# A change to a kernel

A Trainium2 kernel in Tile. Each change is traced through the code before it is run; then its result is given, and at the end why.

## The inputs

From the reference program:

~~~python
D_MODEL = 1024
BATCH = 1
SEQ = 256
DEPTH = 1
ATT_HEAD_DIM = 128
ATT_HEADS = 8
ATT_WIDTH = ATT_HEADS * ATT_HEAD_DIM
MOBA_BLOCK = 256
MOBA_TOPK = 3
MOBA_QCHUNK = 64
REL_BUCKETS = 32
REL_MAX_DIST = 2048
MLSTM_HEADS = 4
MLSTM_WIDTH = D_MODEL
MLSTM_HEAD_DIM = MLSTM_WIDTH // MLSTM_HEADS
MLSTM_CHUNK = 64
QKV_BLOCK = 4
CONV_WIDTH = 4
MIX_WIDTH = ATT_WIDTH + MLSTM_WIDTH
IN_COLS = 4 * ATT_WIDTH + 2 * MLSTM_WIDTH
RMS_EPS = 1e-6
LN_EPS = 1e-5
kernel_name = "hymba_moba_mlstm_sandwich"
_first_inputs = setup_inputs
_narrow_inputs = setup_inputs
~~~

The reference program's inputs, by name, type and shape:

~~~text
x: float32 [1, 256, 1024]
rel_bias: float32 [32, 8]
g_pre: float32 [1, 1024]
g_post: float32 [1, 1024]
w_in: float32 [1, 1024, 6144]
conv_w: float32 [1, 4, 1024]
conv_b: float32 [1, 1024]
wq_m: float32 [1, 256, 4, 4]
wk_m: float32 [1, 256, 4, 4]
wv_m: float32 [1, 256, 4, 4]
w_if: float32 [1, 3072, 8]
b_if: float32 [1, 8]
mh_norm: float32 [1, 1024]
skip: float32 [1, 1024]
w_out: float32 [1, 2048, 1024]
~~~

## The kernel

This version passes the check below.

~~~python
import math
from contextlib import ExitStack
import numpy as np
import concourse.bass as bass
import concourse.tile as tile
from concourse import mybir
from concourse._compat import with_exitstack
F32 = mybir.dt.float32
F32R = mybir.dt.float32r
AF = mybir.ActivationFunctionType
OP = mybir.AluOpType
PSUM = bass.MemoryType.PSUM
DRAM = bass.MemoryType.DRAM
P = 128
D = 1024
S = 256
KT = D // P
AH = 8
MH = 4
EH = 256
ROW = 6 * D
NEG = -1.0e30
REL_BUCKETS = 32
REL_MAX_DIST = 2048
RMS_EPS = 1e-6
LN_EPS = 1e-5
WAKE = 5
WAKE2 = 3
VWAIT = 1
GATES = 6
HEADS = 13
HSTEP = 2
ASTEP = 3
def dram(ap, offset, dims):
    return bass.AP(tensor=ap.tensor, offset=ap.offset + offset, ap=[list(d) for d in dims])
@with_exitstack
def hybrid_layer(ctx, tc, x, rel_bias, g_pre, g_post, w_in, conv_w, conv_b, wq_m, wk_m, wv_m,
                 w_if, b_if, mh_norm, skip, w_out, onehot, out):
    nc = tc.nc
    pe, act, dve, pool = nc.tensor, nc.scalar, nc.vector, nc.gpsimd
    cst = ctx.enter_context(tc.tile_pool(name="cst", bufs=1))
    wts = ctx.enter_context(tc.tile_pool(name="wts", bufs=3))
    wrk = ctx.enter_context(tc.tile_pool(name="wrk", bufs=2))
    psm = ctx.enter_context(tc.tile_pool(name="psm", bufs=8, space=PSUM))
    drm = ctx.enter_context(tc.tile_pool(name="drm", bufs=1, space=DRAM))
    ctx.enter_context(tc.manual_schedule())
    def bank(name):
        return psm.tile([P, 512], F32, tag="bank", name=name)
    def raw_tile(name):
        return wts.tile([P, 2048], F32, tag="raw", name=name, bufs=4)
    def half_kb(name, n):
        return wrk.tile([P, n], F32, tag="kb2", name=name, bufs=6)
    chunks = [("m", c, 4 * D + 256 * c) for c in range(4)]
    chunks += [("g", c, 3 * D + 256 * c) for c in range(4)]
    for pr in range(4):
        if pr == 3:
            chunks += [("z", c, 5 * D + 256 * c) for c in range(4)]
        chunks += [(kind, pr, base + 256 * pr) for kind, base in (("q", 0), ("k", D), ("v", 2 * D))]
    NIN = len(chunks)
    NALL = NIN + 8
    raws, his, los = {}, {}, {}
    def load(n, parts=1, only=None):
        if n >= NALL:
            return
        if n not in raws:
            raws[n] = raw_tile("raw%d" % n)
        r = raws[n]
        if n < NIN:
            r = r.rearrange("p (k c) -> p k c", c=256)
            w = KT // parts
            for i in only or range(parts):
                nc.sync.dma_start(r[:, i * w:(i + 1) * w, :],
                                  dram(w_in, i * w * P * ROW + chunks[n][2],
                                       [[ROW, P], [P * ROW, w], [1, 256]]))
        else:
            nc.sync.dma_start(r.rearrange("p (k c) -> p k c", c=D),
                              dram(w_out, order[n - NIN] * P * D, [[D, P], [P * D, 2], [1, D]]))
    def split_hi(n, i, parts=2):
        if n >= NALL:
            return
        if i == 0:
            his[n] = wts.tile([P, 2048], F32R, tag="hi", name="hi%d" % n)
        w = 2048 // parts
        sl = slice(i * w, (i + 1) * w)
        act.copy(his[n][:, sl], raws[n][:, sl])
    def split_lo(n, i, parts=2):
        if n >= NALL or n < 0:
            return
        if i == 0:
            los[n] = wts.tile([P, 2048], F32R, tag="lo", name="lo%d" % n)
        w = 2048 // parts
        sl = slice(i * w, (i + 1) * w)
        dve.tensor_tensor(los[n][:, sl], raws[n][:, sl], his[n][:, sl].bitcast(F32), OP.subtract)
    order = [8, 10, 12, 14, 0, 2, 4, 6]
    big = ctx.enter_context(tc.tile_pool(name="big", bufs=1))
    vecs = cst.tile([64, P], F32, name="vecs")
    xin = raw_tile("xin").rearrange("p (t d) -> p t d", d=D)
    nc.gpsimd.dma_start(vecs[0:8, :], dram(g_pre, 0, [[P, 8], [1, P]]))
    def load_x(c):
        for t in range(2):
            nc.sync.dma_start(xin[:, t, c * 512:(c + 1) * 512],
                              dram(x, t * P * D + c * 512, [[D, P], [1, 512]]))
    load_x(0)
    load(0, parts=4, only=(0, 1))
    load_x(1)
    load(0, parts=4, only=(2, 3))
    load(1, parts=2)
    ones = cst.tile([P, 256], F32, name="ones")
    dve.memset(ones, 1.0)
    ident = cst.tile([P, P], F32, name="ident")
    pool.affine_select(ident, ones[:, 0:P], pattern=[[1, P]], compare_op=OP.is_equal, fill=0.0,
                       base=0, channel_multiplier=-1)
    nhalf = cst.tile([P, 2], F32, name="nhalf")
    pool.memset(nhalf, -0.5)
    wake = wrk.tile([P, 2], F32, name="wake")
    act.activation(wake, ones[:, 0:2], AF.Silu)
    def stay_awake(n):
        wk = bank("wake")
        for _ in range(n):
            pe.matmul(wk[:, 0:P], ones[:, 0:P], ones[:, 0:P], start=True, stop=True)
    stay_awake(WAKE)
    cols = cst.tile([P, 64], F32, name="cols")
    hhi = cst.tile([P, KT, S], F32R, name="hhi")
    hlo = cst.tile([P, KT, S], F32R, name="hlo")
    xc = big.tile([P, KT, S], F32, name="xc")
    hp = {}
    def turn(k0):
        for k in range(k0, k0 + 4):
            hp[k] = bank("hp")
        for t in range(2):
            for k in range(k0, k0 + 4):
                pe.transpose(hp[k][:, t * P:(t + 1) * P], xin[:, t, k * P:(k + 1) * P], ident)
        if k0 == 0:
            vp = bank("vp")
            pe.transpose(vp[:, 0:8], vecs[0:8, :], ident[0:8, 0:8])
            dve.tensor_copy(cols[:, 0:8], vp[:, 0:8])
        for k in range(k0, k0 + 4):
            act.activation(hhi[:, k, :], hp[k][:, 0:S], AF.Copy, scale=cols[:, k:k + 1])
            dve.scalar_tensor_tensor(hlo[:, k, :], hp[k][:, 0:S], cols[:, k:k + 1],
                                     hhi[:, k, :].bitcast(F32), op0=OP.mult, op1=OP.subtract)
            if k % 2 == 1:
                split_hi(0, k // 2, parts=4)
                split_lo(0, k // 2, parts=4)
    rcol = cst.tile([P, 2], F32, name="rcol")
    rbc = cst.tile([P, S], F32, name="rbc")
    def rms_sums():
        junk = xc.rearrange("p a b -> p (a b)")
        ss = wrk.tile([P, 2], F32, name="ss")
        act.activation(junk[:, 0:D], xin[:, 0, :], AF.Square, accum_out=ss[:, 0:1])
        dve.scalar_tensor_tensor(junk[:, D:], xin[:, 1, :], 1.0, xin[:, 1, :], op0=OP.mult,
                                 op1=OP.mult, accum_out=ss[:, 1:2])
        return ss
    def rms_root(ss):
        dve.tensor_scalar(ss, ss, 1.0 / D, RMS_EPS, op0=OP.mult, op1=OP.add)
        pool.tensor_tensor(rcol, ss, nhalf, OP.pow)
    def rms_diag():
        dg = half_kb("dg", S)
        for t in range(2):
            dve.tensor_scalar(dg[:, t * P:(t + 1) * P], ident, rcol[:, t:t + 1], None, op0=OP.mult)
        return dg
    def rms_spread(dg):
        rp = bank("rp")
        pe.matmul(rp[:, 0:S], ones[:, 0:P], dg, start=True, stop=True)
        dve.tensor_copy(rbc, rp[:, 0:S])
    wgt = cst.tile([P, 16, 32], F32, name="wgt")
    sel = cst.tile([P, 8], F32, name="sel")
    bif = cst.tile([MH, 2], F32, name="bif")
    bd = big.tile([P, 16, P], F32R, tag="ym0", name="bd").bitcast(F32)
    bda, bdv = bd[:, 0:8, :], bd[:, 8:16, :]
    bias = cst.tile([P, AH, S], F32, name="bias")
    xm = big.tile([P, KT, S + 3], F32, tag="xm", name="xm")
    qp = big.tile([P, KT, S], F32, name="qp")
    v1 = big.tile([P, 2, MH, EH + 1], F32, tag="v1", name="v1")
    tmp = big.tile([P, KT, S], F32, tag="ym1", name="tmp").rearrange("p a b -> p (a b)")
    wb = cst.tile([P, 3, 8, 4], F32, name="wb")
    wk32 = tmp[0:32, 0:128].rearrange("p (t n) -> p t n", n=16)
    wif32 = tmp[0:32, 128:896].rearrange("p (t n) -> p t n", n=32)
    relm = cst.tile([REL_BUCKETS + 1, AH], F32, name="relm")
    oneh = tmp[0:REL_BUCKETS + 1, 896:1280]
    blk = cst.tile([P, 32], F32, name="blk")
    blt = cst.tile([32, P], F32, name="blt")
    def setup_early():
        pool.affine_select(blk, ones[:, 0:32], pattern=[[-4, 32]], compare_op=OP.is_ge, fill=0.0,
                           base=0, channel_multiplier=1)
        pool.affine_select(blk, blk, pattern=[[4, 32]], compare_op=OP.is_ge, fill=0.0,
                           base=3, channel_multiplier=-1)
        pool.affine_select(blt, ones[0:32, 0:P], pattern=[[1, P]], compare_op=OP.is_ge, fill=0.0,
                           base=0, channel_multiplier=-4)
        pool.affine_select(blt, blt, pattern=[[-1, P]], compare_op=OP.is_ge, fill=0.0,
                           base=3, channel_multiplier=4)
        pool.memset(xm[:, :, 0:3], 0.0)
        pool.memset(v1[:, :, :, EH:EH + 1], 1.0)
        pool.memset(relm[REL_BUCKETS:REL_BUCKETS + 1, :], NEG)
    for o, v, n in ((8, conv_w, 32), (40, conv_b, 8), (48, mh_norm, 8), (56, skip, 8)):
        nc.sync.dma_start(vecs[o:o + n, :], dram(v, 0, [[P, n], [1, P]]))
    for i, w in enumerate((wq_m, wk_m, wv_m)):
        nc.sync.dma_start(wb[:, i], dram(w, 0, [[4, P], [512, 8], [1, 4]]))
    nc.sync.dma_start(wk32, dram(wk_m, 0, [[16, 32], [512, 8], [1, 16]]))
    load(2)
    nc.sync.dma_start(wif32, dram(w_if, 0, [[32, 32], [1024, 24], [1, 32]]))
    nc.sync.dma_start(bif, dram(b_if, 0, [[1, MH], [MH, 2]]))
    nc.sync.dma_start(relm[0:REL_BUCKETS, :], rel_bias)
    nc.sync.dma_start(oneh, onehot)
    def setup():
        pool.memset(wgt, 0.0)
        yield 1
        vp2 = bank("vp2")
        pe.transpose(vp2[:, 0:64], vecs, ident[0:64, 0:64])
        dve.tensor_copy(cols[:, 8:64], vp2[:, 8:64])
        dve.tensor_reduce(sel, ident.rearrange("p (j g) -> p g j", g=32)[:, 0:8, :],
                          axis=mybir.AxisListType.X, op=OP.add)
        yield 1
        kr = bank("kr")
        pe.matmul(kr[:, 0:128], blt, wk32.rearrange("p t n -> p (t n)"), start=True, stop=True)
        qk = half_kb("qk", 128).rearrange("p (t j o) -> p t j o", j=4, o=4)
        dve.tensor_tensor(qk, wb[:, 0].unsqueeze(2).to_broadcast([P, 8, 4, 4]),
                          kr[:, 0:128].rearrange("p (t j o) -> p t j o", j=4, o=4), OP.mult)
        aqk = cst.tile([P, 8, 4], F32, name="aqk")
        dve.tensor_reduce(aqk, qk, axis=mybir.AxisListType.X, op=OP.add)
        dve.tensor_scalar(aqk, aqk, EH ** -0.5, None, op0=OP.mult)
        for t in range(8):
            for dst, src in ((bda, aqk), (bdv, wb[:, 2])):
                pool.tensor_tensor(dst[:, t, :].rearrange("p (m j) -> p m j", j=4),
                                   src[:, t, :].unsqueeze(1).to_broadcast([P, 32, 4]),
                                   blk.unsqueeze(2).to_broadcast([P, 32, 4]), OP.mult)
        yield 1
        weff = tmp[:, 1664:1856].rearrange("p (i t g) -> p i t g", i=3, g=8)
        for i in range(3):
            wr = bank("wr")
            pe.matmul(wr[:, 0:256], blt, wif32[:, 8 * i:8 * i + 8, :].rearrange("p t n -> p (t n)"),
                      start=True, stop=True)
            wf = half_kb("wf", 256).rearrange("p (t g o) -> p t g o", g=8, o=4)
            dve.tensor_tensor(wf, wb[:, i].unsqueeze(2).to_broadcast([P, 8, 8, 4]),
                              wr[:, 0:256].rearrange("p (t o g) -> p t g o", g=8, o=4), OP.mult)
            dve.tensor_reduce(weff[:, i], wf, axis=mybir.AxisListType.X, op=OP.add)
            if i < 2:
                yield 1
        dve.tensor_tensor(wgt[:, 0:8, 0:8], weff[:, 0], weff[:, 1], OP.add)
        dve.tensor_copy(wgt[:, 8:16, 0:8], weff[:, 2])
        yield 1
        bp = bank("bp")
        pe.matmul(bp[0:AH, 0:384], relm, oneh, start=True, stop=True)
        brow = tmp[0:AH, 1280:1664]
        dve.tensor_copy(brow, bp[0:AH, 0:384])
        bdr = drm.tile([AH, 384], F32, name="bdr")
        nc.gpsimd.dma_start(bdr, brow)
        btp = drm.tile([AH, P, S], F32, name="btp")
        nc.gpsimd.dma_start(btp, dram(bdr, P - 1, [[384, AH], [-1, P], [1, S]]))
        nc.gpsimd.dma_start(bias, btp.rearrange("h p k -> p h k"))
    side = []
    def spawn(gen, at):
        side.append([at, gen])
    def run_side(slot):
        for item in list(side):
            if item[0] <= slot:
                wait = next(item[1], None)
                if wait is None:
                    side.remove(item)
                else:
                    item[0] = slot + wait
    ymh = yml = None
    dl = cst.tile([P, MH, 384], F32, name="dl")
    gc = cst.tile([P, 4, MH], F32, name="gc")
    u = qp
    def conv(c, ps):
        dve.tensor_tensor(xm[:, 2 * c:2 * c + 2, 3:], ps, rb2, OP.mult)
        yield 1
        cv = half_kb("cv", 512).rearrange("p (i n) -> p i n", n=S)
        for i in range(2):
            f = 2 * c + i
            act.activation(cv[:, i], xm[:, f, 0:S], AF.Copy, scale=cols[:, 8 + f:9 + f])
        yield 1
        for i in range(2):
            f = 2 * c + i
            for j in range(1, 4):
                dve.scalar_tensor_tensor(cv[:, i], xm[:, f, j:j + S],
                                         cols[:, 8 + 8 * j + f:9 + 8 * j + f], cv[:, i],
                                         op0=OP.mult, op1=OP.add)
            yield 1
            act.activation(xc[:, f, :], cv[:, i], AF.Silu, bias=cols[:, 40 + f:41 + f])
        yield VWAIT
        vps = bank("vps").rearrange("p (t n) -> p t n", n=EH)
        for t in range(2):
            for i in range(2):
                f = 2 * c + i
                pe.matmul(vps[:, t, i * P:(i + 1) * P], xm[:, f, 3 + t * P:3 + (t + 1) * P],
                          bdv[:, f, :], start=True, stop=True)
        dve.tensor_copy(v1[:, :, c, 0:EH], vps)
        yield 1
        qps = bank("qps").rearrange("p (a n) -> p a n", n=S)
        for i in range(2):
            pe.matmul(qps[:, i, :], bda[:, 2 * c + i, :], xc[:, 2 * c + i, :], start=True, stop=True)
        act.copy(qp[:, 2 * c:2 * c + 2, :], qps)
    def row(name):
        return cst.tile([MH, S], F32, name=name)
    def gates():
        gp = bank("gp")
        for n in range(16):
            g = n % 4
            rhs = xc[:, n, :] if n < 8 else xm[:, n - 8, 3:]
            pe.matmul(gp[32 * g:32 * g + 32, 0:S], wgt[:, n, :], rhs, start=n < 4, stop=n >= 12,
                      tile_position=(0, 32 * g))
        gsb = half_kb("gsb", S)
        act.copy(gsb, gp[:, 0:S])
        yield 1
        gif = bank("gif").rearrange("p (a n) -> p a n", n=S)
        for a in range(2):
            pe.matmul(gif[0:MH, a, :], sel[:, 4 * a:4 * a + 4], gsb, start=True, stop=True)
        fb, lf, fc, ar, mx, nm, gd = [row(n) for n in ("fb", "lf", "fc", "ar", "mx", "nm", "gd")]
        dve.tensor_scalar(fb, gif[0:MH, 1, :], bif[:, 1:2], None, op0=OP.add)
        dve.scalar_tensor_tensor(lf, fb, -1.0, fb, op0=OP.mult, op1=OP.min)
        yield 1
        act.activation(lf, lf, AF.Exp)
        act.activation(lf, lf, AF.Ln, bias=1.0)
        yield 1
        dve.scalar_tensor_tensor(lf, fb, 0.0, lf, op0=OP.min, op1=OP.subtract)
        dve.tensor_tensor_scan(fc, ones[0:MH, :], lf, 0.0, OP.mult, OP.add)
        dve.scalar_tensor_tensor(ar, gif[0:MH, 0, :], bif[:, 0:1], fc, op0=OP.add, op1=OP.subtract)
        dve.tensor_tensor_scan(mx, ones[0:MH, :], ar, 0.0, OP.mult, OP.max)
        dve.tensor_scalar(nm, mx, -1.0, None, op0=OP.mult)
        dve.tensor_tensor(fb, fc, mx, OP.add)
        yield 1
        act.activation(gd, fb, AF.Exp, scale=-1.0)
        mdr = drm.tile([MH, S], F32, name="mdr")
        nc.gpsimd.dma_start(mdr, nm)
        nc.gpsimd.dma_start(dl[:, :, 0:S], dram(mdr, 0, [[0, P], [S, MH], [1, S]]))
        nc.gpsimd.dma_start(dl[:, :, S:], dram(mdr, P, [[0, P], [S, MH], [1, P]]))
        for o in (0, S):
            pool.affine_select(dl[:, :, o:o + P], dl[:, :, o:o + P], pattern=[[0, MH], [1, P]],
                               compare_op=OP.is_ge, fill=NEG, base=0, channel_multiplier=-1)
        yield 1
        cp = bank("cp")
        for i, (src, t) in enumerate(((ar, 0), (ar, 1), (gd, 0), (gd, 1))):
            pe.transpose(cp[:, 4 * i:4 * i + 4], src[:, t * P:(t + 1) * P], ident[0:MH, 0:MH])
        dve.tensor_copy(gc, cp[:, 0:16].rearrange("p (a h) -> p a h", h=MH))
    def mlstm_head(h):
        act.activation(dl[:, h, 0:S], dl[:, h, 0:S], AF.Exp, bias=gc[:, 0, h:h + 1])
        act.activation(dl[:, h, S:], dl[:, h, S:], AF.Exp, bias=gc[:, 1, h:h + 1])
        yield 1
        sp = bank("sp")
        for i in range(2):
            f = 2 * h + i
            pe.matmul(sp[:, 0:S], xc[:, f, 0:P], qp[:, f, :], start=i == 0, stop=i == 1)
        for i in range(2):
            f = 2 * h + i
            pe.matmul(sp[:, S:384], xc[:, f, P:], qp[:, f, P:], start=i == 0, stop=i == 1)
        g = half_kb("gmat", 384)
        dve.tensor_tensor(g, sp[:, 0:384], dl[:, h, :], OP.mult)
        yield 1
        st = wrk.tile([P, 2, 6], F32, name="st")
        mv = wrk.tile([P, 2, 2], F32, name="mv")
        den = wrk.tile([P, 2], F32, name="den")
        nps = []
        for t in range(2):
            n = bank("nps")
            pe.matmul(n[:, 0:EH + 1], g[:, t * P:(t + 1) * P], v1[:, 0, h, :], start=True, stop=t == 0)
            if t:
                pe.matmul(n[:, 0:EH + 1], g[:, S:], v1[:, 1, h, :], start=False, stop=True)
            nps.append(n)
        for t in range(2):
            dve.bn_stats(st[:, t, :], nps[t][:, 0:EH])
            dve.tensor_copy(den[:, t:t + 1], nps[t][:, EH:EH + 1])
            dve.bn_aggr(mv[:, t, :], st[:, t, :])
        al = wrk.tile([P, 2], F32, name="al")
        dve.scalar_tensor_tensor(al, den, -1.0, gc[:, 2:4, h], op0=OP.mult, op1=OP.max)
        dve.tensor_tensor(al, al, den, OP.max)
        dve.scalar_tensor_tensor(al, al, LN_EPS, al, op0=OP.mult, op1=OP.mult)
        dve.tensor_tensor(al, al, mv[:, :, 1], OP.add)
        pool.tensor_tensor(al, al, nhalf, OP.pow)
        be = wrk.tile([P, 2], F32, name="be")
        dve.scalar_tensor_tensor(be, mv[:, :, 0], -1.0, al, op0=OP.mult, op1=OP.mult)
        yield 1
        hn = wrk.tile([P, 2, EH], F32, name="hn")
        for t in range(2):
            act.activation(hn[:, t, :], nps[t][:, 0:EH], AF.Identity, bias=be[:, t:t + 1],
                           scale=al[:, t:t + 1])
        for e in range(2):
            f = 2 * h + e
            pool.tensor_scalar(u[:, f, :], xc[:, f, :], cols[:, 56 + f:57 + f], None, op0=OP.mult)
        yield 1
        ht = bank("ht").rearrange("p (e n) -> p e n", n=S)
        for e in range(2):
            for t in range(2):
                pe.transpose(ht[:, e, t * P:(t + 1) * P], hn[:, t, e * P:(e + 1) * P], ident)
        for e in range(2):
            f = 2 * h + e
            dve.scalar_tensor_tensor(u[:, f, :], ht[:, e, :], cols[:, 48 + f:49 + f], u[:, f, :],
                                     op0=OP.mult, op1=OP.add)
    gs, yah = {}, {}
    yal = cst.tile([P, 8, S], F32R, name="yal")
    ym = {}
    gq = {}
    rb2 = rbc.unsqueeze(1).to_broadcast([P, 2, S])
    def attend(h):
        qt, kt, vn = [gq[h // 2][:, i] for i in range(3)]
        i = h % 2
        sp = bank("as")
        pe.matmul(sp[:, 0:S], qt[:, i, P:], kt[:, i, :], start=True, stop=True)
        pe.matmul(sp[:, S:384], qt[:, i, 0:P], kt[:, i, 0:P], start=True, stop=True)
        e = half_kb("ae", 384)
        mn = wrk.tile([P, 2], F32, name="amn")
        rs = wrk.tile([P, 2], F32, name="ars")
        parts = ((0, 0, S), (1, S, 384))
        for a, o, z in parts:
            dve.tensor_tensor_reduce(e[:, o:z], sp[:, o:z], bias[:, h, S - (z - o):], -1.0, 3.0e38,
                                     OP.add, OP.min, mn[:, a:a + 1])
        yield 1
        for a, o, z in parts:
            act.activation(e[:, o:z], e[:, o:z], AF.Exp, scale=-1.0, bias=mn[:, a:a + 1],
                           accum_out=rs[:, a:a + 1])
        yield 1
        dve.reciprocal(rs, rs)
        for a, o, z in parts:
            dve.tensor_scalar(e[:, o:z], e[:, o:z], rs[:, a:a + 1], None, op0=OP.mult)
        yield 1
        tp = bank("atp")
        for n, o in enumerate((S, 0, P)):
            pe.transpose(tp[:, n * P:(n + 1) * P], e[:, o:o + P], ident)
        pt = half_kb("apt", 384)
        act.copy(pt, tp[:, 0:384])
        yield 1
        op = bank("ao")
        pe.matmul(op[:, 0:S], vn[:, 0, i * P:(i + 1) * P], pt[:, 0:S], start=True, stop=False)
        pe.matmul(op[:, P:S], vn[:, 1, i * P:(i + 1) * P], pt[:, S:], start=False, stop=True)
        y = half_kb("ay", S)
        dve.tensor_tensor(y, op[:, 0:S], gs[h], OP.mult)
        yield 1
        yah[h] = big.tile([P, S], F32R, tag="ya%d" % h, name="yah")
        act.copy(yah[h], y)
        yield 1
        dve.tensor_tensor(yal[:, h, :], y, yah[h].bitcast(F32), OP.subtract)
    def gate_a(c, ps):
        g = half_kb("g", 512).rearrange("p (a n) -> p a n", n=S)
        dve.tensor_tensor(g, ps, rb2, OP.mult)
        yield 1
        for i in range(2):
            h = 2 * c + i
            gs[h] = big.tile([P, S], F32, tag="ya%d" % h, name="gs")
            act.activation(gs[h], g[:, i], AF.Silu)
    def gate_z(c, ps):
        if c == 0:
            ym["h"] = big.tile([P, 8, S], F32R, tag="ym1", name="ymh")
            ym["l"] = big.tile([P, 8, S], F32R, tag="ym0", name="yml")
        z = half_kb("zs", 512).rearrange("p (a n) -> p a n", n=S)
        dve.tensor_tensor(z, ps, rb2, OP.mult)
        yield 1
        act.activation(z, z, AF.Silu)
        f = slice(2 * c, 2 * c + 2)
        yield 1
        dve.tensor_tensor(z, z, u[:, f, :], OP.mult)
        yield 1
        act.copy(ym["h"][:, f, :], z)
        yield 1
        dve.tensor_tensor(ym["l"][:, f, :], z, ym["h"][:, f, :].bitcast(F32), OP.subtract)
    def evacuate(n, ps, slot):
        kind, c, _ = chunks[n]
        if kind == "m":
            spawn(conv(c, ps), slot)
            if c == 3:
                spawn(gates(), slot + GATES)
                for h in range(MH):
                    spawn(mlstm_head(h), slot + HEADS + HSTEP * h)
        elif kind == "z":
            spawn(gate_z(c, ps), slot)
        else:
            if kind == "g":
                spawn(gate_a(c, ps), slot)
            elif kind == "q":
                gq[c] = big.tile([P, 3, 2, S], F32, tag=("ym1", "xm", "v1", "xm")[c], name="qkv")
                dve.scalar_tensor_tensor(gq[c][:, 0], ps, P ** -0.5, rb2, op0=OP.mult, op1=OP.mult)
            elif kind == "k":
                dve.tensor_tensor(gq[c][:, 1], ps, rb2, OP.mult)
            else:
                for t in range(2):
                    act.activation(gq[c][:, 2, t], ps[:, t], AF.Copy, scale=rcol[:, t:t + 1])
                spawn(attend(2 * c), slot + 1)
                spawn(attend(2 * c + 1), slot + ASTEP)
    def project(ps, n, m, ks, first, last):
        hi = his[n].rearrange("p (k c) -> p k c", c=256)
        lo = los[n].rearrange("p (k c) -> p k c", c=256)
        pairs = ((hi, hhi), (hi, hlo), (lo, hhi))
        for j in ks:
            wt, ht = pairs[j]
            for k in range(KT):
                a, b = wt[:, k, m * P:(m + 1) * P], ht[:, k, :]
                if chunks[n][0] == "v":
                    a, b = ht[:, k, m * P:(m + 1) * P], wt[:, k, :]
                pe.matmul(ps[:, m, :], a, b, start=first and j == ks[0] and k == 0,
                          stop=last and j == ks[-1] and k == KT - 1, skip_group_check=n == 0)
    def project_first(ps, k0, j):
        hi = his[0].rearrange("p (k c) -> p k c", c=256)
        lo = los[0].rearrange("p (k c) -> p k c", c=256)
        wt, ht = ((hi, hhi), (hi, hlo), (lo, hhi))[j]
        for k in range(k0, k0 + 4):
            for i in range(2):
                pe.matmul(ps[:, i, :], wt[:, k, i * P:(i + 1) * P], ht[:, k, :],
                          start=k == 0 and i == 0 and j == 0, stop=k == 7 and i == 1 and j == 2,
                          skip_group_check=True)
    def split_next(n, m):
        split_hi(n + 2, m)
        if m == 0:
            if n > 0:
                split_lo(n + 1, 1)
        else:
            split_lo(n + 2, 0)
        if m == 0 and n > 0:
            load(n + 3)
    turn(0)
    stay_awake(WAKE2)
    turn(4)
    setup_early()
    slot = 0
    done = None
    for n in range(NIN):
        ps = bank("proj").rearrange("p (m n) -> p m n", n=S)
        for m in range(2):
            if n == 1 and m == 1:
                rms_spread(dg)
            if done is not None and (n, m) != (1, 0):
                evacuate(*done, slot)
                done = None
            run_side(slot)
            if n == 0:
                if m == 0:
                    for j in range(3):
                        project_first(ps, 0, j)
                    split_hi(1, 0)
                    split_hi(1, 1)
                    ss0 = rms_sums()
                    split_lo(1, 0)
                    rms_root(ss0)
                    split_lo(1, 1)
                    dg = rms_diag()
                    spawn(setup(), 1)
                    load(3)
                else:
                    for j in range(3):
                        project_first(ps, 4, j)
            else:
                project(ps, n, m, (0, 1, 2), True, True)
            split_next(n, m)
            slot += 1
        done = (n, ps)
    pieces = ((0, 0, 512), (0, 512, 512), (1, 0, 512), (1, 512, 256), (1, 768, 256))
    acc = []
    def multiply_out(j, p):
        n = NIN + j
        t, c, w = pieces[p]
        for i in range(2):
            f = (order[j] + i) % 8
            yh, yl = (yah[f], yal[:, f]) if order[j] < 8 else (ym["h"][:, f], ym["l"][:, f])
            for q, (yt, wt) in enumerate(((yh, his[n]), (yl, his[n]), (yh, los[n]))):
                pe.matmul(acc[p][:, 0:w], yt[:, t * P:(t + 1) * P], wt[:, i * D + c:i * D + c + w],
                          start=j == 0 and i == 0 and q == 0, stop=j == 7 and i == 1 and q == 2)
    steps = [(((j,), (0, 1)), ((j,), (2, 3, 4))) for j in range(6)]
    steps += [(((6,), (0, 1)), ((7,), (0, 1))), (((6, 7), (2,)), ((6, 7), (3, 4)))]
    xr = go = None
    def finish(p, first, last):
        t, c, w = pieces[p]
        a = acc[p][:, 0:w]
        sq = half_kb("sq", 512)
        act.activation(sq[:, 0:w], a, AF.Square, accum_out=ss[t][:, p:p + 1])
        if first:
            dve.tensor_scalar(ms[t], ss[t][:, p:p + 1], 1.0 / D, RMS_EPS, op0=OP.mult, op1=OP.add)
        else:
            dve.tensor_scalar(ms[t], ss[t][:, p:p + 1], 1.0 / D, ms[t], op0=OP.mult, op1=OP.add)
        dve.tensor_tensor(ob[:, t, c:c + w], a, go[:, c:c + w], OP.mult)
        if last:
            pool.tensor_tensor(ms[t], ms[t], nhalf[:, 0:1], OP.pow)
    def store(t, c, w, queue):
        o = ob[:, t, c:c + w]
        dve.scalar_tensor_tensor(o, o, ms[t], xr[:, t, c:c + w], op0=OP.mult, op1=OP.add)
        queue.dma_start(dram(out, t * P * D + c, [[D, P], [1, w]]), o)
    ss = [wrk.tile([P, 8], F32, name="oss") for _ in range(2)]
    ms = [wrk.tile([P, 1], F32, name="oms") for _ in range(2)]
    for j in range(8):
        for m in range(2):
            if done is not None:
                evacuate(*done, slot)
                done = None
            run_side(slot)
            if not acc:
                acc = [bank("acc%d" % p) for p in range(5)]
            js, ps = steps[j][m]
            for p in ps:
                for jj in js:
                    multiply_out(jj, p)
                if j == 7 and m == 0:
                    finish(0, True, False)
                    finish(1, False, True)
                    store(0, 0, 512, nc.sync)
                    store(0, 512, 512, nc.sync)
                elif j == 7:
                    finish(p - 1, p == 3, False)
            split_next(NIN + j, m)
            slot += 1
        if j == 3:
            xr = raw_tile("xr").rearrange("p (t d) -> p t d", d=D)
            nc.sync.dma_start(xr, dram(x, 0, [[D, P], [P * D, 2], [1, D]]))
            go = raw_tile("go")
            nc.sync.dma_start(go[:, 0:D], dram(g_post, 0, [[0, P], [1, D]]))
            ob = raw_tile("ob").rearrange("p (t d) -> p t d", d=D)
    assert not side
    finish(4, False, True)
    store(1, 0, 384, nc.sync)
    store(1, 384, 384, nc.scalar)
    store(1, 768, 256, nc.sync)
_INS = ["x", "rel_bias", "g_pre", "g_post", "w_in", "conv_w", "conv_b", "wq_m", "wk_m", "wv_m",
        "w_if", "b_if", "mh_norm", "skip", "w_out"]
_OUT = ((1, S, D), "float32")
def _distance_onehot():
    hot = np.zeros((REL_BUCKETS + 1, 384), np.float32)
    half = REL_BUCKETS // 2
    for j in range(384):
        n = 255 - j
        if n < 0:
            b = REL_BUCKETS
        elif n < half:
            b = n
        else:
            b = half + int(math.log(n / half) / math.log(REL_MAX_DIST / half) * (REL_BUCKETS - half))
            b = min(b, REL_BUCKETS - 1)
        hot[b, j] = 1.0
    return hot
def kernel(**inputs):
    import concourse.bacc as _bacc
    import concourse.tile as _tile
    from concourse.bass_utils import run_bass_kernel_spmd as _run
    nc = _bacc.Bacc("TRN2", target_bir_lowering=False, num_devices=1)
    arrays, args = {}, []
    for name in _INS:
        a = np.ascontiguousarray(inputs[name])
        arrays["in_%s_dram" % name] = a
        args.append(nc.dram_tensor("in_%s_dram" % name, a.shape, mybir.dt.from_np(a.dtype),
                                   kind="ExternalInput").ap())
    hot = _distance_onehot()
    arrays["in_onehot_dram"] = hot
    args.append(nc.dram_tensor("in_onehot_dram", hot.shape, F32, kind="ExternalInput").ap())
    args.append(nc.dram_tensor("out_0_dram", _OUT[0], F32, kind="ExternalOutput").ap())
    with _tile.TileContext(nc) as tc:
        hybrid_layer(tc, *args)
    r = _run(nc, [arrays], core_ids=[0])
    return r.results[0]["out_0_dram"]
~~~

## The check

Each version is built for the chip and then run in the instruction-level simulator with its race detector on. The run must end, and the outputs must be finite and agree with the reference within bounds. A version can fail by a data race, a semaphore race, a deadlock, NaN or inf, wrong values, a read of memory that it has not written, or a refusal by the build. The simulator fills memory that was never written with NaN and refuses most reads of bytes that still belong to an earlier tile. Tile gives a tile its slot at its first write; tiles of one tag take their slots in the order in which the code first writes them, while other ready work may be reordered; a deadlock over slots is found when the kernel is built.

## Change 1, to the kernel above

~~~diff
--- before.py
+++ after.py
@@ -27,10 +27,11 @@
 WAKE = 5
 WAKE2 = 3
 VWAIT = 1
-GATES = 6
-HEADS = 13
+CONV = (1, 2, 3, 4)
+GATES = 9
+HEADS = 17
 HSTEP = 2
-ASTEP = 3
+ASTEP = 2
 def dram(ap, offset, dims):
     return bass.AP(tensor=ap.tensor, offset=ap.offset + offset, ap=[list(d) for d in dims])
 @with_exitstack
@@ -59,16 +60,14 @@
     NIN = len(chunks)
     NALL = NIN + 8
     raws, his, los = {}, {}, {}
-    def load(n, parts=1, only=None):
+    def load(n, parts=1):
         if n >= NALL:
             return
-        if n not in raws:
-            raws[n] = raw_tile("raw%d" % n)
-        r = raws[n]
+        r = raws[n] = raw_tile("raw%d" % n)
         if n < NIN:
             r = r.rearrange("p (k c) -> p k c", c=256)
             w = KT // parts
-            for i in only or range(parts):
+            for i in range(parts):
                 nc.sync.dma_start(r[:, i * w:(i + 1) * w, :],
                                   dram(w_in, i * w * P * ROW + chunks[n][2],
                                        [[ROW, P], [P * ROW, w], [1, 256]]))
@@ -95,15 +94,14 @@
     big = ctx.enter_context(tc.tile_pool(name="big", bufs=1))
     vecs = cst.tile([64, P], F32, name="vecs")
     xin = raw_tile("xin").rearrange("p (t d) -> p t d", d=D)
-    nc.gpsimd.dma_start(vecs[0:8, :], dram(g_pre, 0, [[P, 8], [1, P]]))
+    nc.scalar.dma_start(vecs[0:8, :], dram(g_pre, 0, [[P, 8], [1, P]]))
     def load_x(c):
         for t in range(2):
             nc.sync.dma_start(xin[:, t, c * 512:(c + 1) * 512],
                               dram(x, t * P * D + c * 512, [[D, P], [1, 512]]))
     load_x(0)
-    load(0, parts=4, only=(0, 1))
     load_x(1)
-    load(0, parts=4, only=(2, 3))
+    load(0, parts=4)
     load(1, parts=2)
     ones = cst.tile([P, 256], F32, name="ones")
     dve.memset(ones, 1.0)
@@ -128,12 +126,12 @@
         for k in range(k0, k0 + 4):
             hp[k] = bank("hp")
         for t in range(2):
+            if k0 == 0 and t == 1:
+                vp = bank("vp")
+                pe.transpose(vp[:, 0:8], vecs[0:8, :], ident[0:8, 0:8])
+                dve.tensor_copy(cols[:, 0:8], vp[:, 0:8])
             for k in range(k0, k0 + 4):
                 pe.transpose(hp[k][:, t * P:(t + 1) * P], xin[:, t, k * P:(k + 1) * P], ident)
-        if k0 == 0:
-            vp = bank("vp")
-            pe.transpose(vp[:, 0:8], vecs[0:8, :], ident[0:8, 0:8])
-            dve.tensor_copy(cols[:, 0:8], vp[:, 0:8])
         for k in range(k0, k0 + 4):
             act.activation(hhi[:, k, :], hp[k][:, 0:S], AF.Copy, scale=cols[:, k:k + 1])
             dve.scalar_tensor_tensor(hlo[:, k, :], hp[k][:, 0:S], cols[:, k:k + 1],
@@ -146,9 +144,9 @@
     def rms_sums():
         junk = xc.rearrange("p a b -> p (a b)")
         ss = wrk.tile([P, 2], F32, name="ss")
-        act.activation(junk[:, 0:D], xin[:, 0, :], AF.Square, accum_out=ss[:, 0:1])
-        dve.scalar_tensor_tensor(junk[:, D:], xin[:, 1, :], 1.0, xin[:, 1, :], op0=OP.mult,
-                                 op1=OP.mult, accum_out=ss[:, 1:2])
+        for t in range(2):
+            act.activation(junk[:, t * D:(t + 1) * D], xin[:, t, :], AF.Square,
+                           accum_out=ss[:, t:t + 1])
         return ss
     def rms_root(ss):
         dve.tensor_scalar(ss, ss, 1.0 / D, RMS_EPS, op0=OP.mult, op1=OP.add)
@@ -264,7 +262,7 @@
     u = qp
     def conv(c, ps):
         dve.tensor_tensor(xm[:, 2 * c:2 * c + 2, 3:], ps, rb2, OP.mult)
-        yield 1
+        yield CONV[c]
         cv = half_kb("cv", 512).rearrange("p (i n) -> p i n", n=S)
         for i in range(2):
             f = 2 * c + i
@@ -439,7 +437,7 @@
             act.activation(gs[h], g[:, i], AF.Silu)
     def gate_z(c, ps):
         if c == 0:
-            ym["h"] = big.tile([P, 8, S], F32R, tag="ym1", name="ymh")
+            ym["h"] = big.tile([P, 8, S], F32R, tag="v1", name="ymh")
             ym["l"] = big.tile([P, 8, S], F32R, tag="ym0", name="yml")
         z = half_kb("zs", 512).rearrange("p (a n) -> p a n", n=S)
         dve.tensor_tensor(z, ps, rb2, OP.mult)
@@ -466,7 +464,7 @@
             if kind == "g":
                 spawn(gate_a(c, ps), slot)
             elif kind == "q":
-                gq[c] = big.tile([P, 3, 2, S], F32, tag=("ym1", "xm", "v1", "xm")[c], name="qkv")
+                gq[c] = big.tile([P, 3, 2, S], F32, tag=("ym1", "xm", "ym1", "xm")[c], name="qkv")
                 dve.scalar_tensor_tensor(gq[c][:, 0], ps, P ** -0.5, rb2, op0=OP.mult, op1=OP.mult)
             elif kind == "k":
                 dve.tensor_tensor(gq[c][:, 1], ps, rb2, OP.mult)
@@ -487,15 +485,15 @@
                     a, b = ht[:, k, m * P:(m + 1) * P], wt[:, k, :]
                 pe.matmul(ps[:, m, :], a, b, start=first and j == ks[0] and k == 0,
                           stop=last and j == ks[-1] and k == KT - 1, skip_group_check=n == 0)
-    def project_first(ps, k0, j):
+    def project_first(ps, k0):
         hi = his[0].rearrange("p (k c) -> p k c", c=256)
         lo = los[0].rearrange("p (k c) -> p k c", c=256)
-        wt, ht = ((hi, hhi), (hi, hlo), (lo, hhi))[j]
-        for k in range(k0, k0 + 4):
-            for i in range(2):
-                pe.matmul(ps[:, i, :], wt[:, k, i * P:(i + 1) * P], ht[:, k, :],
-                          start=k == 0 and i == 0 and j == 0, stop=k == 7 and i == 1 and j == 2,
-                          skip_group_check=True)
+        for j, (wt, ht) in enumerate(((hi, hhi), (hi, hlo), (lo, hhi))):
+            for k in range(k0, k0 + 2):
+                for i in range(2):
+                    pe.matmul(ps[:, i, :], wt[:, k, i * P:(i + 1) * P], ht[:, k, :],
+                              start=k == 0 and i == 0 and j == 0,
+                              stop=k == 7 and i == 1 and j == 2, skip_group_check=True)
     def split_next(n, m):
         split_hi(n + 2, m)
         if m == 0:
@@ -522,20 +520,20 @@
             run_side(slot)
             if n == 0:
                 if m == 0:
-                    for j in range(3):
-                        project_first(ps, 0, j)
+                    project_first(ps, 0)
+                    project_first(ps, 2)
                     split_hi(1, 0)
                     split_hi(1, 1)
                     ss0 = rms_sums()
                     split_lo(1, 0)
+                    split_lo(1, 1)
                     rms_root(ss0)
-                    split_lo(1, 1)
                     dg = rms_diag()
                     spawn(setup(), 1)
                     load(3)
                 else:
-                    for j in range(3):
-                        project_first(ps, 4, j)
+                    project_first(ps, 4)
+                    project_first(ps, 6)
             else:
                 project(ps, n, m, (0, 1, 2), True, True)
             split_next(n, m)
~~~

### Trace

1. The hunks in diff order.
 - Constants: `CONV = (1, 2, 3, 4)` is new, `GATES` 6→9, `HEADS` 13→17, `ASTEP` 3→2. These alter emission slots only.
 - `load` loses `only` and always makes a new raw tile.
 - The `vecs[0:8]` load moves from the gpsimd queue to the scalar queue. `load(0, parts=4)` becomes one call after `load_x(1)`.
 - `turn`: the `vp` bank and its copy to `cols[:, 0:8]` move between the two `t` passes.
 - `rms_sums`: both squares run on ACT, into `junk` (xc) and `ss`.
 - `conv`: the first yield becomes `CONV[c]`.
 - `ymh`: tag ym1→v1. `gq[2]`: tag v1→ym1.
 - `project_first`: two k per call and all three j inside; `split_lo(1, 1)` goes ahead of `rms_root`; the calls become 0, 2, 4, 6.

2. Slot calendar. Chunk order is m0-3 (n=0..3), g0-3 (4..7), q0 k0 v0 (8..10), q1 k1 v1 (11..13), q2 k2 v2 (14..16), z0-3 (17..20), q3 k3 v3 (21..23), so NIN=24. Chunk n is evacuated at slot 2n+2, except n=0 at slot 3, because `(n, m) != (1, 0)` delays it past `rms_spread`.

3. Does the later conv still feed the gates and heads in time? m3 starts at 8. With `CONV[3]`=4, cv is at 12, taps at 13 and 14, the second Silu at 15, vps/v1 at 16, qps/qp at 17. `gates()` starts at 8+9=17 and stands after conv(3) in `side`; it reads xc (done at 15) and xm (written at 8). Its segments are 17 to 22, with `dl` loaded at 21 and `gc` at 22. Heads start at 25, 27, 29, 31 and use dl, gc, qp, v1. Every producer is emitted first.

4. Tag v1. The v1 tile is last read by head 3 in `pe.matmul(n[:, 0:EH + 1], g[:, S:], v1[:, 1, h, :]`. Head 3's segments are 31 to 35 and this is its third, slot 33. `ymh` is created at 36 and first written by `act.copy(ym["h"][:, f, :], z)` at 39. Bytes: v1 is 2·4·257·4 = 8224, ymh 8192, so the slot does not grow. The write follows the release.

5. Tag ym1 now runs tmp, gq[0], gq[2]. Setup starts at slot 1 and its last segment, reading `brow` and `oneh`, is at 7; q0 writes gq[0] at 18. v0 is evacuated at 22; attend(0) begins at 23, attend(1) at 22+2=24. attend(1) reads `vn` in its fifth segment, slot 28. q2 is evacuated at 30. Does any reader of gq[0] come after 30? No; 28 is the last, a margin of two slots. gq[2] is read until attend(5)'s slot 40, and no later tile has that tag.

6. Tag xm: xm is last read by gates at 17, and gq[1] arrives at 24. gq[1]'s last read is attend(3) at 30+4=34; gq[3] arrives at 44. Tag ym0: bd is last read by qps at 17; `yml` is first written at 40. Both are clear.

7. kb2 has 6 slots; can the new overlap hold seven live tiles? cv lives 4-7, 6-9, 9-12, 12-15. The early extras are dg up to 3, qk at 3, wf at 4 to 6, then g from 10 and gsb at 17 to 18: at most about three live. For attend starting at s: ae s..s+3, apt s+3..s+4, ay s+4..s+6. At 27, gmat, apt0, ae1 enter; ay0 and apt1 join, so at most 5. Slot 40 is a peak: zs0, zs1, ay4, apt5 enter; attend(5) reads apt5, then writes ay5 (5); z2 adds zs2. Even counting apt5 as live that is six. zs0 ends in the same slot, ay4 at 41, and zs3 appears at 42 with zs1, zs2, ay5. No seventh tile exists.

8. Two-buffer `wrk` tags with `ASTEP` 2: `amn` lives s to s+1 and `ars` s+1 to s+2; partners sit one slot apart and the next pair six later, so two at most. Heads keep a step of two. The PSUM banks cross slots only as `proj` and the two `nps`; attend banks are consumed inside their own segment. In the output phase five acc banks are joined by single attend banks, within 8.

9. `project_first`. The start flag falls only on k=0, i=0, j=0. The Trainium skill (PSUM) states that a first matmul clears the written bits of the whole 2 KiB bank, and that a later one without the flag overwrites where the bit is clear. So i=1 at columns 256..511 overwrites first and adds afterwards. Calls 0, 2 cover k=0..3 at m=0 and 4, 6 cover 4..7 at m=1: 48 matmuls, each (j,k,i) once. The stop falls on k=7, i=1, j=2, the last issued. Operands for k≥4 come from `turn(4)`, emitted before the loop.

10. `turn(0)`: the `vp` transpose writes its own bank between passes, and `cols[:, 0:8]` is written before the first `scale=cols[:, k:k + 1]`. Live banks are wake, four hp and vp, fewer than 8. The `vecs` rows 0:8 arrive by a plain ACT-issued load; the Trainium skill (DMA) gives plain copies to SP or ACT. Rows 8:64 arrive separately before vp2 reads all 64.

11. `load`: is any n loaded twice, now that the guard is gone? Explicit calls are 0, 1, 2, 3; `load(n + 3)` runs only for n>0, giving 4 onward. Each once. Raw slots: xin, raw0, raw1, raw2 fill four; `load(3)` comes after `rms_sums` has read xin and after both splits of raw0. `only` has no caller left.

12. `rms_sums`: `junk[:, t * D:(t + 1) * D]` covers 0..1023 and 1024..2047 of 8·256 = 2048 elements; both `ss` columns are written before `rms_root`. xc is overwritten by conv later, before any read of it. `split_lo(1, 1)` needs his[1] part 1, written by `split_hi(1, 1)` above it.

13. Tail: gate_z(3) ends at 46; acc starts at 48 with f=0. v3 is evacuated at 48, attend(7) runs 50 to 56, and `yah[7]` is used from j=6, m=1 at slot 61. `side` is empty at the assert.

14. Forecast: no fault was met. The riskiest new access is q2's write into gq[0]'s former slot at 30; `ASTEP = 2` and the v0 evacuation at 22 put the last `vn` read at 28, which closes it. The kb2 peak of six is the next tightest, and it fits.

Verdict before the run: it passes the check (chance of passing: 91 in 100).

### Result

The version passed the check.

## Why change 1 passed

A near version deadlocked:

~~~text
DeadlockException: Deadlock detected!
Tile raw20_1716 (needed by I-1717, InstDMACopy from kernel.py::71) is waiting for a slot of tag 'raw' of pool 'wts' (bufs=4); all of that tag's slots are held by raw16_1255, raw17_1366, raw18_1486, raw19_1607.
Tile qkv_1441 (needed by I-1442, InstTensorScalarPtr from kernel.py::468) is waiting for a slot of tag 'v1' of pool 'big' (bufs=1); all of that tag's slots are held by v1_116.
If the tiles on a line above must be live at the same time, raise bufs= for their tag or give some of them another tag.
  line 638, in kernel: with _tile.TileContext(nc) as tc:
~~~

From that version to this one:

~~~diff
--- before.py
+++ after.py
@@ -32,5 +32,5 @@
 HEADS = 17
 HSTEP = 2
-ASTEP = 3
+ASTEP = 2
 def dram(ap, offset, dims):
     return bass.AP(tensor=ap.tensor, offset=ap.offset + offset, ap=[list(d) for d in dims])
@@ -438,5 +438,5 @@
     def gate_z(c, ps):
         if c == 0:
-            ym["h"] = big.tile([P, 8, S], F32R, tag="ym1", name="ymh")
+            ym["h"] = big.tile([P, 8, S], F32R, tag="v1", name="ymh")
             ym["l"] = big.tile([P, 8, S], F32R, tag="ym0", name="yml")
         z = half_kb("zs", 512).rearrange("p (a n) -> p a n", n=S)
@@ -465,5 +465,5 @@
                 spawn(gate_a(c, ps), slot)
             elif kind == "q":
-                gq[c] = big.tile([P, 3, 2, S], F32, tag=("ym1", "xm", "v1", "xm")[c], name="qkv")
+                gq[c] = big.tile([P, 3, 2, S], F32, tag=("ym1", "xm", "ym1", "xm")[c], name="qkv")
                 dve.scalar_tensor_tensor(gq[c][:, 0], ps, P ** -0.5, rb2, op0=OP.mult, op1=OP.mult)
             elif kind == "k":
~~~

The deciding place is the single-slot tag `v1`. The change sets `HEADS = 17`, so with m3 evacuated at slot 8 the heads start at 25, 27, 29 and 31. Heads 2 and 3 read `v1` in their third segments, at 31 and 33. q2 (n=14) is evacuated at slot 30.

In the near version `gq[2]` had tag `v1`. Its first write, a `dve.scalar_tensor_tensor`, was therefore emitted at 30, ahead of those readers and of the DVE `gmat` work they need. The tile waits for `v1` to be released, and the release waits for work behind it. The message names this: `qkv_1441` waits for tag `v1`, held by `v1_116`. The `raw20_1716` line is likely a consequence, since `split_lo` on the same engine stalls too.

The rule comes from the code's emission order and the message: with `bufs=1` under `tc.manual_schedule()`, a reader of the old tile that is issued by the same engine as the new tile's first write, or that needs work of that engine, must have that read or work emitted before the write.

Here `("ym1", "xm", "ym1", "xm")[c]` puts `gq[2]` behind `gq[0]`, last read at 28. `ymh` takes `v1`, first written at 39, after 33. Left on `ym1`, `ymh` at 39 would precede `attend(5)`'s read of `gq[2]` at 40 (not run).

In the kernel before the change `HEADS = 13` protected the old tags: `v1` was last read at 29.

On a chip. No chip run of this version is shown, and a pass in the simulator leaves that open.

The trace in hindsight. The forecast was right. Steps 4 and 5 decided it: `v1` last read at 33 against `ymh` at 39, and `gq[0]` last read at 28 against q2 at 30. The recount gives the same slots.

Step 8 is false in "PSUM banks cross slots only as `proj` and the two `nps`": `gif` is written at 18 and read again at 20 by the `ar` line. It is also false in "the next pair six later" for the last pair: v2 is at 34 and v3 at 48, 14 later.

The pass settles the doubts about slots, kb2 and banks in the check. No step rested on left-out lines.

To carry over. When a change delays generators that read a tile in a `bufs=1` tag, recompute the slot of its last read and compare it with the slot of the first write of the next tile of that tag, for every tag that is moved in exchange as well.
